# A change to a kernel

A Trainium2 kernel in raw Bass. Each change is traced through the code before it is run; then its result is given, and at the end why.

## The inputs

From the reference program:

~~~python
D_MODEL = 2048
BATCH = 1
SEQ = 512
DEPTH = 1
DEC_BATCH = 8
DEC_SEQ = 4
PAST_LEN = 1024
PAGE_SIZE = 128
N_HEADS = 8
N_KV_HEADS = 2
GQA = N_HEADS // N_KV_HEADS
HEAD_DIM = 128
ATTN_W = N_HEADS * HEAD_DIM
KV_W = N_KV_HEADS * HEAD_DIM
GATE_COLS = 3 * N_HEADS
BLOCK_CMP = 32
STRIDE_CMP = 16
CMP_HID = 256
SEL_BLOCK = 64
TOP_N = 16
WINDOW = 512
Q_BLOCK = 128
CONV_CH = D_MODEL - ATTN_W
CONV_W = 31
IN_COLS = ATTN_W + 6 * KV_W + GATE_COLS + 2 * CONV_CH
D_FF = 5632
FFN_CONV_W = 3
N_MEM = 256
MEM_HEADS = 4
MEM_HEAD_DIM = 128
MEM_W = MEM_HEADS * MEM_HEAD_DIM
ATTN_SCALE = HEAD_DIM ** -0.5
MEM_SCALE = MEM_HEAD_DIM ** -0.5
EPS = 1e-6
kernel_name = 'hymba_nsa_conformer_step'
~~~

The reference program's inputs, by name, type and shape:

~~~text
x_prompt: float32 [1, 512, 2048]
x_sample: float32 [8, 4, 2048]
cache_k_cmp: float32 [1, 80, 128, 2, 128]
cache_v_cmp: float32 [1, 80, 128, 2, 128]
cache_k_sel: float32 [1, 80, 128, 2, 128]
cache_v_sel: float32 [1, 80, 128, 2, 128]
cache_k_win: float32 [1, 8, 512, 2, 128]
cache_v_win: float32 [1, 8, 512, 2, 128]
state_conv: float32 [1, 8, 30, 1024]
state_ffn_conv: float32 [1, 8, 2, 5632]
cache_mem_k: float32 [1, 8, 256, 4, 128]
cache_mem_v: float32 [1, 8, 256, 4, 128]
page_table: int32 [8, 8]
mem_prompt: float32 [1, 256, 2048]
norm_mix_g: float32 [1, 2048]
w_in: float32 [1, 2048, 4632]
b_gate: float32 [1, 24]
cmp_k_pe: float32 [1, 32, 128]
cmp_k_w1: float32 [1, 4096, 256]
cmp_k_b1: float32 [1, 256]
cmp_k_w2: float32 [1, 256, 128]
cmp_v_pe: float32 [1, 32, 128]
cmp_v_w1: float32 [1, 4096, 256]
cmp_v_b1: float32 [1, 256]
cmp_v_w2: float32 [1, 256, 128]
conv_w: float32 [1, 31, 1024]
conv_b: float32 [1, 1024]
conv_ln_g: float32 [1, 1024]
conv_ln_b: float32 [1, 1024]
grp_norm_attn_g: float32 [1, 1024]
grp_norm_conv_g: float32 [1, 1024]
w_out: float32 [1, 2048, 2048]
norm_mem_g: float32 [1, 2048]
mem_norm_g: float32 [1, 2048]
w_mq: float32 [1, 2048, 512]
w_mk: float32 [1, 2048, 512]
w_mv: float32 [1, 2048, 512]
w_mo: float32 [1, 512, 2048]
norm_ffn_g: float32 [1, 2048]
w_ffn_gate: float32 [1, 2048, 5632]
w_ffn_up: float32 [1, 2048, 5632]
ffn_conv_w: float32 [1, 3, 5632]
ffn_conv_b: float32 [1, 5632]
w_ffn_down: float32 [1, 5632, 2048]
norm_final_g: float32 [2048]
~~~

## The kernel

This version passes the check below. Parts that the changes do not touch are left out, as marked.

~~~python
from contextlib import ExitStack
import numpy as np
import concourse.bass as bass
from concourse import mybir
F32 = mybir.dt.float32
I32 = mybir.dt.int32
ALU = mybir.AluOpType
ACT = mybir.ActivationFunctionType
AX_X = mybir.AxisListType.X
ds = bass.ds
P = 128
D = 2048
KT = D // P
SEQ = 512
NB, NT = 8, 4
SAMP = NB * NT
TOK = SEQ + SAMP
HALF = TOK // 2
QB = SEQ // P
HEADS, KV, GQA, DH = 8, 2, 4, 128
ATT = HEADS * DH
KVW = KV * DH
# ... lines 23 to 32 left out
PAST, PAGE = 1024, 128
PAGES = PAST // PAGE
BLK, STR, HID = 32, 16, 256
HT = HID // P
CHUNKS = PAST // STR
NC_S = CHUNKS - 1
NC_P = SEQ // STR - 1
# ... lines 40 to 46 left out
SEG = 4 * KV
T_Q, T_KC, T_VC, T_KS, T_VS, T_KW, T_VW = 0, 8, 10, 12, 14, 16, 18
N_QKV = 20
# ... lines 50 to 53 left out
def constants():
# ... lines 55 to 62 left out
    end = np.arange(NC_P) * STR + BLK - 1
# ... lines 64 to 71 left out
    at, cols = {}, 0
    for n, a in parts.items():
        at[n] = (cols, cols + a.shape[1])
# ... lines 75 to 79 left out
class Chain:
    def __init__(self, eng, sem, base=0):
        self.eng, self.sem, self.n = eng, sem, base
    def tick(self, ins):
        ins.then_inc(self.sem, 1)
        self.n = self.n + 1
# ... lines 86 to 90 left out
def hybrid_step(nc, A, O):
    _, CONST_AT, _ = constants()
    NCONST = max(b for _, b in CONST_AT.values())
    with ExitStack() as ctx:
        def sb(name, shape, dt=F32):
            return ctx.enter_context(nc.sbuf_tensor(name, shape, dt))
        def sem(name):
            return ctx.enter_context(nc.semaphore(name))
        XR = sb("xT_region_b", [P, 2 * KT * TOK + 32])
        XT = XR[:, 0:KT * TOK].rearrange("p (a b) -> p a b", a=KT)
        RB = XR[:, KT * TOK + 32:]
        SPILL = nc.dram_tensor("residual_spill", (P, KT * TOK), F32, kind="Internal").ap()
        RC = sb("region_c", [P, N_QKV * TOK])
        RF = sb("region_f", [P, KT * TOK])
# ... lines 105 to 110 left out
        CMPP = sb("cmpp", [P, 68])
# ... lines 112 to 121 left out
        PTB = sb("page_table", [1, NB * PAGES], I32)
        PS = ctx.enter_context(nc.psum_tensor("ps", [P, 8, 512], F32))
        def cst(name, rows=P):
# ... lines 125 to 132 left out
        def flat(t, off, *shape, rows=P):
            n = int(np.prod(shape))
            v = t[0:rows, off:off + n]
            names = "abcd"[:len(shape)]
            if len(shape) == 1:
                return v
            return v.rearrange(f"p ({' '.join(names)}) -> p {' '.join(names)}", **dict(zip(names, shape)))
        def ring(k, *shape):
            return flat(RING[:, :, :].rearrange("p a b -> p (a b)"), k, *shape)
# ... lines 142 to 144 left out
        C = flat(RC, 0, N_QKV, TOK)
        MIX = flat(RF, 0, KT, TOK)
        PAIR = [PS[:, 2 * j:2 * j + 2, 0:HALF] for j in range(4)]
# ... lines 148 to 156 left out
        PROD = flat(RF, 1920 + CT * (PREV + SAMP), NB, NT, CW)
        SELG = flat(RF, 3408, GQA, P, rows=SAMP)
        WG = flat(RF, 8 * TOK - KT * GATES, KT, GATES)
        GT = flat(VT[:, :, :, :].rearrange("p a b c -> p (a b c)"), 0, TOK, rows=GATES)
        KVR = [flat(RF, 512 * s, 4, DH) for s in range(3)]
        PAIRS = SEG * CHUNKS // 2
        WIDE = PAIRS + KV * (SEQ // STR // 2) + 1
        KX = [flat(XR, 0, STR, 2, WIDE), flat(XR, STR * 2 * WIDE, STR, 2, PAIRS)]
        EXA = EX[:, :, :].rearrange("p a b -> p (a b)")
        SUMR = [EXA[:, HID * s:HID * (s + 1)] for s in range(3)]
        NEXT = SEG * (CHUNKS // 2 - 1)
        NEXTW = NEXT + KV * (SEQ // STR // 2 - 1)
        DIFR = [EXA[:, 3 * HID + NEXTW * s:3 * HID + NEXTW * (s + 1)] for s in range(3)]
        HIDS = flat(RC, T_VS * TOK, HT, SEG * NC_S)
        HIDP = flat(RC, T_KC * TOK, HT, KV * NC_P)
# ... lines 172 to 176 left out
        PGS = [flat(RF, 2304 + 1024 * s, 4, KVW) for s in range(2)]
# ... lines 178 to 183 left out
        s_gain = [sem("gained_by_act"), sem("gained_by_dve")]
        s_xsq = sem("first_squares_ready")
# ... lines 186 to 193 left out
        s_tr = sem("transposed")
# ... lines 195 to 215 left out
        s_spread = sem("gates_spread")
        s_out = sem("stored")
# ... lines 218 to 224 stand in the diff
            jobs[name] = total
            total += n
        def end_of(name):
            names = list(jobs)
            k = names.index(name)
            return jobs[names[k + 1]] if k + 1 < len(names) else total
        def turned(eng, upto):
            for p in range(2):
                if (upto + 1 - p) // 2:
                    eng.wait_ge(s_te[p], (upto + 1 - p) // 2)
# ... lines 235 to 250 left out
        ROOTS = {n: k - (k > 1) for n, (k, _, _) in NRM.items()}
        HBASE, c = {}, 0
        for name, n in (("mix", 16), ("gconv", 8), ("gattn", 8), ("mem", 16), ("ffn", 16)):
            HBASE[name] = c
# ... lines 255 to 261 stand in the diff
            for l in range(STR):
                if l % 2 == 0 and p_ < 3:
                    PAGE_AT[8 * p_ + 8 + l // 2] = c
# ... lines 265 to 268 left out
        W2_AT[3] = c
# ... lines 270 to 273 left out
        def kv_stored(kk):
            return 16 * sum(kv_stores(j) for j in range(kk) if j % 3 == kk % 3)
        SQ = [EX[:, k, 0:TOK] for k in range(2)]
        def bank(k):
            return PS[:, 6 + k % 2, :]
# ... lines 279 to 289 left out
        def state_job(k):
            m = k - jobs["state"]
# ... lines 292 to 302 stand in the diff
        def gsmp_job(k):
            return [(GSMP[:, :, :].rearrange("p k j -> p (k j)"), bank(k)[:, 0:6])]
# ... lines 305 to 308 left out
        def ucap_job(k):
            which, m = divmod(k - jobs["ucap"], 2)
            n = PREV if which == 0 else SAMP
            return [(UR[which][0:n, m * 512:m * 512 + 512], bank(k)[0:n, :])]
        def page_job(step, kv):
            b, pg4 = divmod(step % 8, 2)
            at = (b * KV + kv) * (CHUNKS // 2) + pg4 * 16
            return [(KX[step // 8 % 2][:, :, :, at:at + 16], bank(PAGE_AT[step] + kv).rearrange("p (m e l) -> p l e m", e=2, l=STR))]
        def w2_job(p_, n):
            kind, half = divmod(p_, 2)
            src = bank(W2_AT[p_] + n)
            if kind == 0:
                if n:
                    return [(KC[:, 2 * SEG * NC_S:2 * SEG * NC_S + KV * NC_P], src[:, 0:KV * NC_P])]
                return [(KC[:, half * SEG * NC_S:(half + 1) * SEG * NC_S], src[:, 0:SEG * NC_S])]
            if n == 2:
                return [(VCP[0:NC_P], src[0:NC_P, 0:KV * DH].rearrange("p (s d) -> p s d", s=KV))]
            return [(VC[0:NC_S, half * SEG + 4 * n:half * SEG + 4 * n + 4, :], src[0:NC_S].rearrange("p (s d) -> p s d", s=4))]
# ... lines 327 to 331 left out
        for kv, qb in UNITS:
# ... lines 333 to 353 left out
        s_fir = sem("cmp_operands_ready")
# ... lines 355 to 358 left out
        s_sp = sem("residual_spilled")
        s_xb = sem("residual_back")
        s_kst = [sem(f"kv_rows_stored{k}") for k in range(3)]
        s_ge = sem("cmp_gelu")
        s_pg = [sem(f"pages_loaded{k}") for k in range(2)]
        s_ptb = sem("page_table_loaded")
        QA = flat(RB, 0, KV, P)
        QP = flat(RB, 256, KV, NB, P)
        KTS = [flat(RB, 2304 + 2048 * s, 2048) for s in range(1)]
        PSS = flat(RB, 4352, KV, 1056)
        PSW = flat(RB, 6464, KV, 544)
        PSC = flat(RB, 7552, KV, 2, NC_S)
        PTS = ring(4096, KV, 15, P)
        PCT = flat(RB, 7808, KV, P)
        IMP = flat(RB, 8064, KV, N_SEL)
# ... lines 374 to 382 stand in the diff
        s_vwin = [sem(f"window_values_loaded{k}") for k in range(2)]
# ... lines 384 to 387 left out
        s_kt = sem("sample_keys_used")
# ... lines 389 to 427 left out
        AT = flat(RC, 0, 8, TOK)
# ... lines 429 to 477 left out
        def mem_job(k):
# ... lines 479 to 487 left out
            if k < end_of("ms"):
# ... lines 489 to 494 stand in the diff
                dst = PTS[0:NC_S, kv, 14, :] if gated else PCT[0:NC_S, kv, :]
                return [(dst, bank(k)[0:NC_S, 0:P])]
            if k < end_of("s_win"):
                b, kv = divmod(k - jobs["s_win"], 2)
# ... lines 499 to 506 stand in the diff
                         bank(k)[:, b % 4 * 32 + b % 2 * 16:][:, 0:16].rearrange("p (g t) -> p g t", g=GQA))
                        for b in range(4 * quarter, 4 * quarter + 4)]
            kv, m = divmod(k - jobs["s_p"], 4)
# ... lines 510 to 540 left out
        def steps(eng, n, body, peel=False):
# ... lines 542 to 547 left out
        def _(sp):
# ... lines 549 to 568 left out
            for k, kind in enumerate("kv"):
                sp.dma_start(CMPR[34 * k:34 * k + BLK, :], A[f"cmp_{kind}_pe"][0]).then_inc(s_rows, 16)
                sp.dma_start(CMPR[34 * k + BLK:34 * k + 34, :],
                             A[f"cmp_{kind}_b1"].rearrange("o (f p) -> (o f) p", p=P)).then_inc(s_rows, 16)
                sp.dma_start(W2[:, k, :, :], A[f"cmp_{kind}_w2"][0].rearrange("(f p) d -> p f d", p=P)).then_inc(s_w2, 16)
# ... lines 574 to 578 left out
            sp.dma_start(PTB[:, :], A["page_table"].rearrange("b n -> (b n)").rearrange("(o n) -> o n", o=1)).then_inc(s_ptb, 16)
            glu_slabs(0, 2, 4)
            turned(sp, end_of("x"))
            sp.dma_start(SPILL, XR[:, 0:KT * TOK]).then_inc(s_sp, 16)
            with sp.Fori(1, 4) as i:
                glu_slabs(i)
            with sp.Fori(0, 5) as i:
                for j in range(4):
                    sp.wait_ge(s_used[j], i + SGR["qkv"])
                    sp.dma_start(RING[:, j, :].rearrange("p (t n) -> p t n", t=KT),
                                 w_tiles(w_in)[:, :, ds(i * 512 + j * P, P)]).then_inc(s_slab[j], 16)
# ... lines 590 to 593 left out
            def w1_slab(kind, j):
                sp.wait_ge(s_used[j], SGR["w1k"] + kind)
                w1 = A[f"cmp_{'kv'[kind]}_w1"][0].rearrange("(l p) f -> p l f", p=P)
                sp.dma_start(RING[:, j, :].rearrange("p (l f) -> p l f", l=8), w1[:, 8 * j:8 * j + 8, :]).then_inc(s_slab[j], 16)
            for step in range(32):
                p_, r = divmod(step, 8)
                b, pg4 = divmod(r, 2)
                kind, half = divmod(p_, 2)
                if step >= 2:
                    sp.wait_ge(s_tr, PAGE_AT[step - 2] + 2)
                for k in range(4):
                    at = (half * 4 + b) * PAGES + pg4 * 4 + k
                    page = sp.value_load(PTB[0:1, at:at + 1], min_val=0, max_val=79)
# ... lines 607 to 614 stand in the diff
                if step == 25:
                    w1_slab(1, 1)
                    w1_slab(1, 3)
            sp.wait_ge(s_pv, 8)
            for b in range(NB):
# ... lines 620 to 631 stand in the diff
                elif b == 1:
                    sp.wait_ge(s_kt, 2 * NB)
                else:
                    sp.wait_ge(s_so, b - 1)
                for k in range(PAGES if b == 0 else PAGES // 2):
                    page = sp.value_load(PTB[0:1, b * PAGES + k:b * PAGES + k + 1], min_val=0, max_val=79)
                    sp.dma_start(VSEL[b % 2][:, k * KVW:(k + 1) * KVW],
                                 A["cache_v_sel"][0, ds(page, 1)].rearrange("o t k d -> (o t) (k d)")).then_inc(s_vsel[b % 2], 16)
# ... lines 640 to 685 left out
            for f0, n, gu, gd in ffn_plan:
# ... lines 687 to 698 left out
                rows = w_dn[f0 * P:(f0 + n) * P, :].rearrange("(m j p) n -> p j m n", j=2, p=P)
# ... lines 700 to 712 left out
        def _(pe):
            def tr_bank(k):
                if k >= 2:
                    pe.wait_ge(s_te[k % 2], k // 2)
            def turn(dst, src):
                n = src.shape[0]
                return pe.transpose(dst, src, IDENT[0:n, 0:n])
# ... lines 720 to 733 left out
            def norm_sum(name, src=None, at=0):
                _, base, n = NRM[name]
# ... lines 736 to 840 left out
            def first_group():
                for j in range(4):
# ... lines 843 to 848 left out
                    for kt in range(KT):
                        if j == 0:
                            pe.wait_ge(s_gain[kt % 2], kt // 2 + 1)
# ... lines 852 to 874 left out
                    tile(j, KT, lambda kt: w[:, kt, :], hrhs(HTL)).then_inc(s_used[j], 1)
# ... lines 876 to 881 stand in the diff
                    tr_bank(k)
                    for tt in range(5):
                        n = P if tt < 4 else SAMP
                        ins = turn(bank(k)[0:n, tt * GATES:(tt + 1) * GATES], GT[:, tt * P:tt * P + n])
# ... lines 886 to 907 left out
                if g == 2:
                    norm_sum("lnvar", at=6)
                if g >= 3:
# ... lines 911 to 917 stand in the diff
                        ins.then_inc(s_tr, 1)
                if g == 3:
                    turned(pe, jobs["kvtok"] + 5)
                    norm_sum("gconv", at=6)
            def bank_clear(g):
                if g == 0:
                    turned(pe, end_of("gate"))
                if g == 1:
                    pe.wait_ge(s_mu, 1)
# ... lines 927 to 933 stand in the diff
                    pe.wait_ge(s_ps[j], PGR["qkv"] + g)
# ... lines 935 to 937 left out
                    tile(j, KT, lambda kt: w[:, kt, :], hrhs(HTL)).then_inc(s_used[j], 1)
# ... lines 939 to 954 stand in the diff
                for n in range(W2N[p_]):
                    k = W2_AT[p_] + n
                    tr_bank(k)
# ... lines 958 to 968 left out
                    else:
                        for kv in range(KV):
                            for f in range(HT):
                                mm = pe.matmul(bank(k)[0:NC_P, kv * DH:(kv + 1) * DH], HIDP[:, f, kv * NC_P:(kv + 1) * NC_P],
                                               W2[:, 1, f, :], start=(f == 0), stop=(f == 1))
                    mm.then_inc(s_tr, 1)
# ... lines 975 to 981 stand in the diff
                kind, half = divmod(p_, 2)
                later = NEXT if half else NEXTW
                for l in range(STR):
                    g = p_ * STR + l
                    for j in (l // 8, 2 + l // 8):
                        pe.wait_ge(s_slab[j], 16 * (SGR["w1k"] + kind + 1))
                    pe.wait_ge(s_fir, g + 1)
                    first, last = l == 0, l == STR - 1
                    for f in range(HT):
                        c = slice(f * P, (f + 1) * P)
                        for r in ((0, 1, 2), (2, 1, 0))[f]:
                            if p_ and first:
                                pe.wait_ge(*((s_my, 2 * p_ - 1 + f), (s_yy, 4 * p_ - 3 + 2 * f), (s_yy, 4 * p_ - 2 + 2 * f))[r])
                            lhs = (SUMR[g % 3][:, c], w1[:, l, c], w1[:, STR + l, c])[r]
                            rhs = (KX[half][:, l, 1, :], KX[half][:, l, 0, :], DIFR[g % 3][:, 0:later])[r]
                            mm = pe.matmul(PS[:, 3 * f + r, 0:rhs.shape[1]], lhs, rhs, start=first, stop=last)
                            if f and r and half and l % 8 == 7:
                                mm.then_inc(s_used[l // 8 + 2 * (r - 1)], 1)
                    mm.then_inc(s_lu, 1)
                    if l % 2 == 0 and p_ < 3:
                        page_turn(8 * p_ + 8 + l // 2)
# ... lines 1003 to 1005 left out
            def scores(u):
# ... lines 1007 to 1010 left out
                at = 2 * SEG * NC_S + kv * NC_P
# ... lines 1012 to 1015 left out
                for h in range(GQA):
# ... lines 1017 to 1021 left out
                    pe.matmul(PS[:, 2 * (s % 2) + 1, 0:n], q, C[:, T_KS + kv, 0:n], start=True, stop=True).then_inc(s_sc, 1)
# ... lines 1023 to 1051 left out
            for kv in range(KV):
                for b in range(NB):
                    at = (b * KV + kv) * NC_S
                    pe.matmul(PS[:, kv, 0:NC_S], QP[:, kv, b, :], KC[:, at:at + NC_S], start=(b == 0), stop=(b == NB - 1))
                pe.matmul(PS[:, kv, 64:96], QA[:, kv, :], C[:, T_KS + kv, SEQ:TOK], start=True, stop=True)
                pe.matmul(PS[:, kv, 96:128], QA[:, kv, :], C[:, T_KW + kv, SEQ:TOK], start=True, stop=True).then_inc(s_s1, 1)
            for kv in range(KV):
                pe.wait_ge(s_ss_, 1)
                for gated in range(2):
                    k = jobs["s_cmp"] + 2 * kv + gated
                    tr_bank(k)
                    turn(bank(k)[0:NC_S, 0:P], PSC[:, kv, gated, :]).then_inc(s_tr, 1)
# ... lines 1064 to 1069 left out
            def rows_turned(quarter):
                pe.wait_ge(s_sor, quarter + 1)
                for kv in range(KV):
                    k = jobs["s_o"] + 2 * quarter + kv
                    tr_bank(k)
                    turn(bank(k)[:, 0:P], SOUT[:, quarter, kv * DH:(kv + 1) * DH]).then_inc(s_tr, 1)
            kt_win = KTS[0].rearrange("p (s k t) -> p s k t", s=2, k=2)
            for b in range(NB + 1):
                if b < NB:
                    pe.wait_ge(s_sraw[b % 2], 16 * (b // 2 + 1))
# ... lines 1080 to 1085 left out
                if b:
                    turned(pe, jobs["s_win"] + 2 * b)
                    for kv in range(KV):
# ... lines 1089 to 1110 stand in the diff
                    k = jobs["s_p"] + 4 * kv + m
                    tr_bank(k)
# ... lines 1113 to 1240 left out
            for b in range(NB):
                pe.wait_ge(s_vmr[b % 2], 16 * (b // 2 + 1))
                for h in range(MH):
                    at = h * SAMP + b * NT
# ... lines 1245 to 1274 left out
            for f0, n, gu, gd in ffn_plan:
# ... lines 1276 to 1279 left out
                at, last = AT[:, 0:n, :].rearrange("p (m j) t -> p j m t", j=2), 7 * ((f0 + n) // 2 - 1)
# ... lines 1281 to 1287 left out
                for i in range(4):
# ... lines 1289 to 1295 left out
                    first, end, _ = late_turned(i)
# ... lines 1297 to 1308 left out
            rows = [P] * 4 + [SAMP]
# ... lines 1310 to 1319 left out
        def _(act):
            def turned_tile(k, job):
                if k % 2 == 0:
                    act.wait_ge(s_tr, k + 1)
                    for dst, src in job(k):
                        ins = act.activation(dst, src, ACT.Copy)
                    ins.then_inc(s_te[0], 1)
# ... lines 1327 to 1334 left out
            def squares(name, src, ready, pair=0):
                _, base, n = NRM[name]
# ... lines 1337 to 1360 left out
            for kt in range(0, KT, 2):
                act.activation(HTL[:, kt, :], XT[:, kt, :], ACT.Copy, scale=VEC[:, kt, 0:1]).then_inc(s_gain[0], 1)
            for kt in range(KT):
                if kt >= 3:
                    act.wait_ge(s_xad, kt - 2)
                act.activation(SQ[kt % 2] if kt else SG[:, :], XT[:, kt, :], ACT.Square).then_inc(s_xsq, 1)
# ... lines 1367 to 1385 left out
            with act.Fori(1, 4) as i:
# ... lines 1387 to 1396 stand in the diff
                    if g == 4 and j == 0:
                        act.wait_ge(s_ust, 16 * (1 + NB))
                    act.activation(halves(C[:, 4 * g + j, :]), PAIR[j], ACT.Copy).then_inc(s_ps[j], 1)
                    if j == 0:
                        if g == 0:
                            turned_tiles("gate", gate_job)
                        if g == 1:
                            turned_tiles("ucap", ucap_job)
                            turned_tiles("gsmp", gsmp_job)
                        if g == 2:
                            squares("lnvar", lambda kt: MIX[:, CT + kt, :], lambda kt: act.wait_ge(s_mu, kt + 1), pair=3)
                        if g >= 3:
# ... lines 1409 to 1422 stand in the diff
                        act.wait_ge(s_kst[r], kv_stored(15 + r))
# ... lines 1424 to 1431 stand in the diff
                for l in range(STR):
                    if l % 2 == 0 and p_ < 3:
                        pages_turned(8 * p_ + 8 + l // 2)
# ... lines 1435 to 1437 left out
                act.wait_ge(s_lu, STR * (p_ + 1))
                for f in range(HT):
                    act.activation(HOD[f][:, 0:width], PS[:, 3 * f, 0:width], ACT.Copy).then_inc(s_my, 1)
                if p_:
                    act.wait_ge(s_tr, W2_AT[p_ - 1] + W2N[p_ - 1])
                for f in range(HT):
                    act.wait_ge(s_yy, 4 * p_ + 2 * f + 2)
                    if half == 0:
                        act.wait_ge(s_cb, 2 * kind + f + 1)
# ... lines 1447 to 1475 left out
            act.wait_ge(s_smx, 1)
# ... lines 1477 to 1492 stand in the diff
                               accum_out=SSM[:, 2 + kv:3 + kv]).then_inc(s_se, 1)
# ... lines 1494 to 1496 left out
            for b in range(1, NB):
# ... lines 1498 to 1500 left out
                if b == 1:
                    act.wait_ge(s_kt, 2 * NB)
                else:
                    act.wait_ge(s_so, b - 1)
                for k in range(PAGES // 2, PAGES):
                    page = act.value_load(PTB[0:1, b * PAGES + k:b * PAGES + k + 1], min_val=0, max_val=79)
                    act.dma_start(VSEL[b % 2][:, k * KVW:(k + 1) * KVW],
                                  A["cache_v_sel"][0, ds(page, 1)].rearrange("o t k d -> (o t) (k d)")).then_inc(s_vsel[b % 2], 16)
# ... lines 1509 to 1574 left out
            for f0, n, gu, gd in ffn_plan:
# ... lines 1576 to 1600 left out
                for i in range(4):
# ... lines 1602 to 1607 left out
                    first, end, job = late_turned(i)
# ... lines 1609 to 1621 left out
        def _(dve):
            own = Chain(dve, s_dv)
            def turned_tile(k, job):
                if k % 2 == 1:
                    dve.wait_ge(s_tr, k + 1)
                    for dst, src in job(k):
                        ins = dve.tensor_copy(dst, src)
                    ins.then_inc(s_te[1], 1)
# ... lines 1630 to 1722 left out
            def conv_tiles(i):
                loop = Chain(dve, s_cvl, i * STEPS)
                for t in range(2):
# ... lines 1726 to 1730 left out
                    first, second = PAIR[2 * t][:, 0, :], PAIR[2 * t][:, 1, :]
# ... lines 1732 to 1740 left out
                    dve.tensor_copy(UC[:, ds(ct, 1), 0:PREV].rearrange("p o t -> p (o t)"), E[:, SEQ:SEQ + PREV]).then_inc(s_ps[2 * t], 1)
                    dve.tensor_copy(UC[:, ds(ct, 1), PREV:].rearrange("p o (b t) -> p (o b) t", b=NB), S[:, :, PREV:]).then_inc(s_ps[2 * t + 1], 1)
# ... lines 1743 to 1755 left out
                    dve.tensor_copy(MIX[:, ds(ct + CT, 1), HALF:].rearrange("p o t -> p (o t)"), RS[:, HALF:TOK]).then_inc(s_cv, 1)
            conv_tiles(0)
            with dve.Fori(1, 4) as i:
# ... lines 1759 to 1765 stand in the diff
            turned_tiles("gate", gate_job)
            turned_tiles("ucap", ucap_job)
            turned_tiles("gsmp", gsmp_job)
            dve.wait_ge(s_ss, NRM["lnmu"][1] + CT)
            own.step(dve.tensor_scalar(halves(RS[:, :]), PAIR[3], 1.0 / CCH, None, ALU.mult))
            for kt in range(CT):
                dve.tensor_tensor(MIX[:, CT + kt, :], MIX[:, CT + kt, :], RS[:, :], ALU.subtract).then_inc(s_mu, 1)
# ... lines 1773 to 1776 left out
                                         op0=ALU.mult, op1=ALU.mult).then_inc(s_yl, 1)
            dve.wait_ge(s_yl, CT)
# ... lines 1779 to 1795 stand in the diff
                    own.tick(dve.tensor_copy(KX[0][:, :, :, at:at + 16],
# ... lines 1797 to 1802 stand in the diff
                g, kx = p_ * STR + l, KX[half]
                if l == 0:
                    turned(dve, PAGE_AT[8 * p_ + 7] + 2)
                    own.wait()
                for j in (l // 8, 2 + l // 8):
                    dve.wait_ge(s_slab[j], 16 * (SGR["w1k"] + kind + 1))
                if g >= 3:
                    dve.wait_ge(s_lu, g - 2)
                for segs, n, at, to in ((SEG, CHUNKS // 2, 0, 0), (KV, SEQ // STR // 2, PAIRS, NEXT))[:1 if half else 2]:
                    even, odd = [kx[:, l, j, at:at + segs * n].rearrange("p (s n) -> p s n", s=segs) for j in range(2)]
                    own.tick(dve.tensor_tensor(DIFR[g % 3][:, to:to + segs * (n - 1)].rearrange("p (s n) -> p s n", s=segs),
                                               even[:, :, 1:n], odd[:, :, 0:n - 1], ALU.subtract))
                read = own.n
                own.tick(dve.tensor_tensor(SUMR[g % 3], w1[:, l, :], w1[:, STR + l, :], ALU.add))
                dve.wait_ge(s_dv, read)
                dve.tensor_tensor(kx[:, l, 0, :], kx[:, l, 0, :], kx[:, l, 1, :], ALU.subtract).then_inc(s_fir, 1)
            def outputs_summed(p_):
                kind, half = divmod(p_, 2)
                width = PAIRS if half else WIDE
                dve.wait_ge(s_lu, STR * (p_ + 1))
                for f in range(HT):
# ... lines 1824 to 1832 left out
                if half == 0:
# ... lines 1834 to 1836 left out
                    own.wait()
                    for f in range(HT):
# ... lines 1839 to 1847 stand in the diff
                    operands(0, 0)
                    operands(0, 1)
# ... lines 1850 to 1970 left out
            for b in range(NB):
                if b >= 2:
                    dve.wait_ge(s_kt, b - 1)
                for k in range(jobs["s_win"] + 2 * b, jobs["s_win"] + 2 * b + 2):
                    turned_tile(k, s_job)
            dve.wait_ge(s_kt, NB)
            for kv in range(KV):
# ... lines 1978 to 1984 stand in the diff
            dve.wait_ge(s_imr, 2)
# ... lines 1986 to 2008 left out
            for quarter in range(2):
                dve.wait_ge(s_so, 4 * quarter + 4)
                dve.tensor_copy(SOUT[:, quarter, :], PS[:, quarter, 0:KVW]).then_inc(s_sor, 1)
# ... lines 2012 to 2015 left out
            dve.tensor_tensor(OTS[0], b12, b11, ALU.subtract).then_inc(s_osum, 1)
# ... lines 2017 to 2020 left out
            dve.tensor_tensor(OTS[1], b22, OTS[0], ALU.subtract).then_inc(s_osum, 1)
            dve.tensor_tensor(b12, b22, b12, ALU.subtract).then_inc(s_osum, 1)
            dve.wait_ge(s_osum, 2)
            dve.tensor_tensor(OTS[2], b21, OTS[1], ALU.subtract).then_inc(s_osum, 1)
# ... lines 2025 to 2124 left out
            for f0, n, gu, gd in ffn_plan:
# ... lines 2126 to 2193 left out
                for i in range(4):
# ... lines 2195 to 2198 left out
                    first, end, job = late_turned(i)
# ... lines 2200 to 2220 left out
        def _(pool):
# ... lines 2222 to 2227 left out
            turned(pool, end_of("ucap"))
            store(O[8][0, 0], UR[0][0:PREV, :], s_ust)
            for b in range(NB):
# ... lines 2231 to 2237 stand in the diff
                        store(O[2 + t][0, 0, tt * P:(tt + 1) * P], rows, s_kst[kk % 3])
                    elif m < 2:
                        store(O[12 + t][0].rearrange("b t k d -> (b t) k d"), rows[0:SAMP], s_kst[kk % 3])
# ... lines 2241 to 2244 left out
            pool.wait_ge(s_sp, 16)
            pool.dma_start(XR[:, 0:KT * TOK], SPILL).then_inc(s_xb, 16)
# ... lines 2247 to 2262 left out
            for s in range(3):
                pool.wait_ge(s_kst[s], kv_stored(15 + s))
# ... lines 2265 to 2274 left out
def kernel(**inputs):
# ... lines 2276 to 2278 left out
    consts, _, gate_rows = constants()
    given = {n: np.ascontiguousarray(inputs[n]) for n in _INS}
    given["consts"], given["gate_rows"] = consts, gate_rows
    arrays, A = {}, {}
    for n, a in given.items():
        arrays[f"in_{n}"] = a
        A[n] = nc.dram_tensor(f"in_{n}", a.shape, mybir.dt.from_np(a.dtype), kind="ExternalInput").ap()
# ... lines 2286 to 2289 left out
~~~

## The check

Each version is built for the chip and then run in the instruction-level simulator with its race detector on. The run must end, and the outputs must be finite and agree with the reference within bounds. A version can fail by a data race, a semaphore race, a deadlock, NaN or inf, wrong values, a read of memory that it has not written, or a refusal by the build. The simulator fills memory that was never written with NaN and refuses most reads of bytes that still belong to an earlier tile.

## Change 1, to the kernel above

~~~diff
--- before.py
+++ after.py
@@ -218,7 +218,7 @@
         s_pool = sem("pool_own")
         jobs, total = {}, 0
         for name, n in (("x", 20), ("vec", 1), ("conv", 1), ("state", 4), ("cmpp", 1),
-                        ("gate", 1), ("ucap", 4), ("gsmp", 1), ("kvtok", 15), ("cmp", 72), ("attn", 48),
+                        ("gate", 1), ("ucap", 4), ("gsmp", 1), ("kvtok", 10), ("pages", 12), ("kvlast", 5), ("cmp", 60), ("attn", 48),
                         ("s_cmp", 4), ("s_win", 2 * NB), ("s_sel", 4 * NB), ("s_p", 8), ("s_o", 4),
                         ("memr", 8), ("memk", 2), ("mp", 8), ("ms", 2 * NB), ("msp", 1),
                         ("ffp", 2), ("ffs", 11), ("y", 15)):
@@ -255,7 +255,9 @@
             c += n
         W2N = (2, 1, 3, 2)
         PAGE_AT, W2_AT, c = {}, {}, jobs["cmp"]
-        for step in range(8):
+        for step in range(6):
+            PAGE_AT[step] = jobs["pages"] + 2 * step
+        for step in (6, 7):
             PAGE_AT[step] = c
             c += 2
         for p_ in range(4):
@@ -292,11 +294,14 @@
             return [(STT[:, 2 * m:2 * m + 2, :], bank(k)[:, 0:480].rearrange("p (a t) -> p a t", a=2))]
         def cmpp_job(k):
             return [(CMPP[:, :], bank(k)[:, 0:68])]
+        def kv_at(kk):
+            return jobs["kvtok"] + kk if kk < 10 else jobs["kvlast"] + kk - 10
         def kvtok_job(k):
-            m, tt = divmod(k - jobs["kvtok"], 5)
+            kk = k - jobs["kvtok"] if k < end_of("kvtok") else 10 + k - jobs["kvlast"]
+            m, tt = divmod(kk, 5)
             n = P if tt < 4 else SAMP
             src = bank(k).rearrange("p (a d) -> p a d", a=4)
-            out = [(KVR[(k - jobs["kvtok"]) % 3][0:n], src[0:n])]
+            out = [(KVR[kk % 3][0:n], src[0:n])]
             if m:
                 out.append((VT[0:n, tt, 2 * m - 2:2 * m, :], src[0:n, 2:4]))
             return out
@@ -374,9 +379,13 @@
         PEN = flat(RB, 8100, KV, 16)
         SEQL = flat(RB, 8140, KV, 2, 14)
         SOUT = flat(RB, 4352, 2, KVW)
-        SRAW = [ring(2048 * s, 2048) for s in range(2)]
         WRAW = [ring(2048 * s, 4, KVW) for s in range(2)]
         s_sraw = [sem(f"sample_rows_loaded{k}") for k in range(2)]
+        s_skey = [sem(f"sample_key_pages_loaded{k}") for k in range(3)]
+        def key_page(b, k):
+            slot = (b + 2) % 3
+            at = 2048 * slot + k * KVW
+            return ring(at + (128 if slot == 2 and k == 7 else 0), KVW)
         VSEL = [ring(0, 2048), KTS[0]]
         VWIN = [ring(2048 + 1024 * s, 4, KVW) for s in range(2)]
         s_vsel = [sem(f"sample_values_loaded{k}") for k in range(2)]
@@ -489,6 +498,17 @@
                 b, tt = divmod(k - jobs["ms"], 2)
                 return [(KMS[b % 2][:, :, tt * P:(tt + 1) * P], bank(k).rearrange("p (a t) -> p a t", a=4))]
             return [(PMST.rearrange("p a b -> p (a b)"), bank(k)[:, 0:256])]
+        def turned_keys(b):
+            return PSS[:, :, 0:PAST] if b % 2 else KTS[0].rearrange("p (k t) -> p k t", k=2)
+        def key_pages(eng, b, first, end):
+            if b in (1, 2):
+                eng.wait_ge(s_tr, jobs["s_win"] + 2 * (NB - 2 + b))
+            if b >= 3:
+                eng.wait_ge(s_tr, jobs["s_sel"] + 4 * (b - 2))
+            for k in range(first, end):
+                page = eng.value_load(PTB[0:1, b * PAGES + k:b * PAGES + k + 1], min_val=0, max_val=79)
+                eng.dma_start(key_page(b, k),
+                              A["cache_k_sel"][0, ds(page, 1)].rearrange("o t k d -> (o t) (k d)")).then_inc(s_skey[(b + 2) % 3], 16)
         def s_job(k):
             if k < end_of("s_cmp"):
                 kv, gated = divmod(k - jobs["s_cmp"], 2)
@@ -499,8 +519,8 @@
                 return [(KTS[0].rearrange("p (s k t) -> p s k t", s=2, k=2)[:, b % 2, kv, :], bank(k))]
             if k < end_of("s_sel"):
                 r, h = divmod(k - jobs["s_sel"], 2)
-                kv = r % 2
-                return [(KTS[0].rearrange("p (k h t) -> p k h t", k=2, h=2)[:, kv, h, :], bank(k))]
+                b, kv = divmod(r, 2)
+                return [(turned_keys(b)[:, kv, 512 * h:512 * (h + 1)], bank(k))]
             if k >= jobs["s_o"]:
                 quarter, kv = divmod(k - jobs["s_o"], 2)
                 return [(C[:, kv * GQA:(kv + 1) * GQA, SEQ + b * NT:SEQ + (b + 1) * NT],
@@ -607,8 +627,12 @@
                     sp.dma_start(PGS[step % 2][:, k, :],
                                  A[f"cache_{'kv'[kind]}_cmp"][0][ds(page, 1)].rearrange("o t k d -> (o t) (k d)")).then_inc(s_pg[step % 2], 16)
                 if step == 1:
-                    for j in (0, 2, 1, 3):
-                        w1_slab(0, j)
+                    w1_slab(0, 0)
+                    w1_slab(0, 1)
+                if step == 3:
+                    w1_slab(0, 2)
+                if step == 5:
+                    w1_slab(0, 3)
                 if step == 21:
                     w1_slab(1, 0)
                     w1_slab(1, 2)
@@ -620,12 +644,10 @@
                 if b >= 2:
                     sp.wait_ge(s_tr, jobs["s_win"] + 2 * (b - 1))
                 sp.dma_start(WRAW[b % 2], A["cache_k_win"][0, b].rearrange("(t p) k d -> p t (k d)", p=P)).then_inc(s_sraw[b % 2], 16)
-            for b in range(NB):
-                sp.wait_ge(s_tr, jobs["s_win"] + 2 * (NB - 1 + (b > 0)) if b < 2 else jobs["s_sel"] + 4 * (b - 1))
-                for k in range(PAGES):
-                    page = sp.value_load(PTB[0:1, b * PAGES + k:b * PAGES + k + 1], min_val=0, max_val=79)
-                    sp.dma_start(SRAW[b % 2][:, k * KVW:(k + 1) * KVW],
-                                 A["cache_k_sel"][0, ds(page, 1)].rearrange("o t k d -> (o t) (k d)")).then_inc(s_sraw[b % 2], 16)
+                if b == 1:
+                    key_pages(sp, 0, 0, PAGES // 2)
+            for b in range(1, NB):
+                key_pages(sp, b, 0, PAGES // 2)
             for b in range(NB):
                 if b == 0:
                     sp.wait_ge(s_tr, end_of("s_sel"))
@@ -876,6 +898,14 @@
             first_group()
             with pe.Fori(1, 4) as i:
                 glu_group(i)
+            def page_turn(step):
+                pe.wait_ge(s_pg[step % 2], 64 * (step // 2 + 1))
+                for kv in range(KV):
+                    k = PAGE_AT[step] + kv
+                    tr_bank(k)
+                    for a in range(4):
+                        ins = turn(bank(k)[:, a * P:(a + 1) * P], PGS[step % 2][:, a, kv * DH:(kv + 1) * DH])
+                    ins.then_inc(s_tr, 1)
             def beside_qkv(g):
                 if g == 0:
                     k = jobs["gate"]
@@ -911,7 +941,7 @@
                     for tt in range(5):
                         n = P if tt < 4 else SAMP
                         m = g - 3
-                        k = jobs["kvtok"] + 5 * m + tt
+                        k = kv_at(5 * m + tt)
                         tr_bank(k)
                         for a in range(4):
                             ins = turn(bank(k)[0:n, a * P:(a + 1) * P], C[:, T_KC + 4 * m + a, tt * P:tt * P + n])
@@ -927,7 +957,7 @@
                 if g == 2 or g == 3:
                     pe.wait_ge(s_rt, g)
                 if g == 4:
-                    turned(pe, jobs["kvtok"] + 10)
+                    turned(pe, end_of("pages"))
             for g in range(5):
                 for j in range(4):
                     pe.wait_ge(s_slab[j], 16 * (SGR["qkv"] + g + 1))
@@ -939,16 +969,11 @@
                     if j == 0:
                         pe.wait_ge(s_ps[3], PGR["qkv"] + g)
                         beside_qkv(g)
+                    if g == 4 and j < 3:
+                        page_turn(2 * j)
+                        page_turn(2 * j + 1)
             pe.wait_ge(s_ps[3], PGR["out"])
             beside_qkv(5)
-            def page_turn(step):
-                pe.wait_ge(s_pg[step % 2], 64 * (step // 2 + 1))
-                for kv in range(KV):
-                    k = PAGE_AT[step] + kv
-                    tr_bank(k)
-                    for a in range(4):
-                        ins = turn(bank(k)[:, a * P:(a + 1) * P], PGS[step % 2][:, a, kv * DH:(kv + 1) * DH])
-                    ins.then_inc(s_tr, 1)
             def second_layer(p_):
                 kind, half = divmod(p_, 2)
                 pe.wait_ge(s_ge, p_ + 1)
@@ -975,7 +1000,7 @@
             for j in range(3):
                 pe.wait_ge(s_ps[j], PGR["out"])
             pe.wait_ge(s_w2, 32)
-            for step in range(8):
+            for step in (6, 7):
                 page_turn(step)
             w1 = RING[:, :, :].rearrange("p a (l f) -> p (a l) f", l=8)
             for p_ in range(4):
@@ -1089,22 +1114,23 @@
                         mm = pe.matmul(PS[:, 4 + kv, :], QP[:, kv, b - 1, :], kt_win[:, (b - 1) % 2, kv, :], start=(b == 1), stop=(b == NB))
                     mm.then_inc(s_kt, 1)
             pe.wait_ge(s_imr, 2)
-            kt_sel = KTS[0].rearrange("p (k h t) -> p k h t", k=2, h=2)
-            for b in range(NB):
-                pe.wait_ge(s_sraw[b % 2], 16 * 4 + 128 * (b // 2 + 1))
-                for kv in range(KV):
-                    for h in range(2):
-                        k = jobs["s_sel"] + 4 * b + 2 * kv + h
-                        tr_bank(k)
-                        for a in range(4):
-                            at = (4 * h + a) * KVW + kv * DH
-                            ins = turn(bank(k)[:, a * P:(a + 1) * P], SRAW[b % 2][:, at:at + DH])
-                        ins.then_inc(s_tr, 1)
-                turned(pe, jobs["s_sel"] + 4 * (b + 1))
-                for kv in range(KV):
-                    for h in range(2):
-                        mm = pe.matmul(PS[:, 2 * kv + h, :], QP[:, kv, b, :], kt_sel[:, kv, h, :], start=(b == 0), stop=(b == NB - 1))
-                mm.then_inc(s_kt, 1)
+            for b in range(NB + 1):
+                if b < NB:
+                    pe.wait_ge(s_skey[(b + 2) % 3], 128 * (b // 3 + 1))
+                    for kv in range(KV):
+                        for h in range(2):
+                            k = jobs["s_sel"] + 4 * b + 2 * kv + h
+                            tr_bank(k)
+                            for a in range(4):
+                                ins = turn(bank(k)[:, a * P:(a + 1) * P], key_page(b, 4 * h + a)[:, kv * DH:(kv + 1) * DH])
+                            ins.then_inc(s_tr, 1)
+                if b:
+                    turned(pe, jobs["s_sel"] + 4 * b)
+                    for kv in range(KV):
+                        for h in range(2):
+                            mm = pe.matmul(PS[:, 2 * kv + h, :], QP[:, kv, b - 1, :], turned_keys(b - 1)[:, kv, 512 * h:512 * (h + 1)],
+                                           start=(b == 1), stop=(b == NB))
+                    mm.then_inc(s_kt, 1)
             pe.wait_ge(s_ss_, 2)
             for kv in range(KV):
                 for m in range(4):
@@ -1387,10 +1413,13 @@
                 glu_gate(i)
             def turned_rows(m):
                 for kk in range(5 * m, 5 * m + 5):
-                    k = jobs["kvtok"] + kk
+                    k = kv_at(kk)
                     if k % 2 == 0 and kk >= 3:
                         act.wait_ge(s_kst[kk % 3], kv_stored(kk))
                     turned_tile(k, kvtok_job)
+            def pages_turned(step):
+                for kv in range(KV):
+                    turned_tile(PAGE_AT[step] + kv, lambda k: page_job(step, kv))
             for g in range(5):
                 for j in range(4):
                     act.wait_ge(s_used[j], SGR["qkv"] + 1 + g)
@@ -1409,14 +1438,17 @@
                             turned_rows(g - 3)
                         if g == 3:
                             squares("gconv", lambda kt: MIX[:, CT + kt, :], lambda kt: act.wait_ge(s_y, kt + 1), pair=3)
+                    if g == 4 and j < 3:
+                        if j == 0:
+                            act.wait_ge(s_gain[1], KT // 2)
+                            act.wait_ge(s_sp, 16)
+                        pages_turned(2 * j)
+                        pages_turned(2 * j + 1)
                     if g == 2 and j == 2:
                         for kt in range(CT):
                             act.wait_ge(s_yl, kt + 1)
                             act.activation(MIX[:, CT + kt, :], MIX[:, CT + kt, :], ACT.Silu, bias=CONVP[:, kt, 33:34]).then_inc(s_y, 1)
             turned_rows(2)
-            def pages_turned(step):
-                for kv in range(KV):
-                    turned_tile(PAGE_AT[step] + kv, lambda k: page_job(step, kv))
             def outputs(p_):
                 if p_ == 2:
                     for r in range(3):
@@ -1424,8 +1456,7 @@
                 for n in range(W2N[p_]):
                     turned_tile(W2_AT[p_] + n, lambda k: w2_job(p_, n))
             act.wait_ge(s_h, HBASE["gattn"])
-            act.wait_ge(s_sp, 16)
-            for step in range(8):
+            for step in (6, 7):
                 pages_turned(step)
             for p_ in range(4):
                 kind, half = divmod(p_, 2)
@@ -1477,16 +1508,22 @@
             for kv in range(KV):
                 act.activation(PSC[:, kv, 0, :], PSC[:, kv, 0, :], ACT.Exp, bias=SNM[:, kv:kv + 1], scale=SCALE,
                                accum_out=SSM[:, kv:kv + 1]).then_inc(s_se, 1)
+            key_pages(act, 0, PAGES // 2, PAGES)
             turned_tiles("s_cmp", s_job)
             for b in range(NB):
                 if b >= 2:
                     act.wait_ge(s_kt, b - 1)
                 for k in range(jobs["s_win"] + 2 * b, jobs["s_win"] + 2 * b + 2):
                     turned_tile(k, s_job)
+            key_pages(act, 1, PAGES // 2, PAGES)
+            key_pages(act, 2, PAGES // 2, PAGES)
             for b in range(NB):
-                act.wait_ge(s_kt, NB + b)
+                if b != 1:
+                    act.wait_ge(s_kt, NB + max(b - 1, 0))
                 for k in range(jobs["s_sel"] + 4 * b, jobs["s_sel"] + 4 * b + 4):
                     turned_tile(k, s_job)
+                if b + 3 < NB:
+                    key_pages(act, b + 3, PAGES // 2, PAGES)
             act.wait_ge(s_smx, 2)
             for kv in range(KV):
                 act.activation(PSS[:, kv, :], PSS[:, kv, :], ACT.Exp, bias=SNM[:, 2 + kv:3 + kv], scale=SCALE,
@@ -1759,7 +1796,7 @@
                 conv_tiles(i)
             def turned_rows(m):
                 for kk in range(5 * m, 5 * m + 5):
-                    k = jobs["kvtok"] + kk
+                    k = kv_at(kk)
                     if k % 2 == 1 and kk >= 3:
                         dve.wait_ge(s_kst[kk % 3], kv_stored(kk))
                     turned_tile(k, kvtok_job)
@@ -1779,17 +1816,9 @@
             turned_rows(0)
             inverse_root()
             normed(CT, lambda kt: MIX[:, CT + kt, :], lambda kt: MIX[:, CT + kt, :], lambda kt: CONVP[:, kt, 34:35])
-            turned_rows(1)
-            turned_rows(2)
             def pages_turned(step):
                 for kv in range(KV):
                     turned_tile(PAGE_AT[step] + kv, lambda k: page_job(step, kv))
-            def outputs(p_):
-                if p_ == 2:
-                    for r in range(3):
-                        dve.wait_ge(s_kst[r], kv_stored(15 + r))
-                for n in range(W2N[p_]):
-                    turned_tile(W2_AT[p_] + n, lambda k: w2_job(p_, n))
             def prompt_rows(kind):
                 for kv in range(KV):
                     at = PAIRS + kv * 16
@@ -1797,6 +1826,20 @@
                                              C[:, T_KC + 2 * kind + kv, 0:SEQ].rearrange("p (m e l) -> p l e m", e=2, l=STR)))
                 for j in range(2):
                     own.tick(dve.tensor_copy(KX[0][:, :, j, WIDE - 1], CMPP[:, 34 * kind + STR * j:34 * kind + STR * (j + 1)]))
+            turned_rows(1)
+            dve.wait_ge(s_gain[0], KT // 2)
+            dve.wait_ge(s_xsq, KT)
+            dve.wait_ge(s_sp, 16)
+            for step in range(6):
+                pages_turned(step)
+            prompt_rows(0)
+            turned_rows(2)
+            def outputs(p_):
+                if p_ == 2:
+                    for r in range(3):
+                        dve.wait_ge(s_kst[r], kv_stored(15 + r))
+                for n in range(W2N[p_]):
+                    turned_tile(W2_AT[p_] + n, lambda k: w2_job(p_, n))
             w1 = RING[:, :, :].rearrange("p a (l f) -> p (a l) f", l=8)
             def operands(p_, l):
                 kind, half = divmod(p_, 2)
@@ -1839,9 +1882,7 @@
                         at = 34 * kind + BLK + f
                         dve.tensor_tensor(BIAS[:, f:f + 1], HEV[f][:, WIDE - 1:WIDE], CMPP[:, at:at + 1], ALU.add).then_inc(s_cb, 1)
             dve.wait_ge(s_h, HBASE["gattn"])
-            dve.wait_ge(s_sp, 16)
-            prompt_rows(0)
-            for step in range(8):
+            for step in (6, 7):
                 pages_turned(step)
             for p_ in range(4):
                 if p_ == 0:
@@ -1978,7 +2019,8 @@
                 own.tick(dve.tensor_tensor_reduce(PSW[:, kv, 0:WIN], PS[:, 4 + kv, :], cst("mask")[:, 0:WIN], 1.0, NEG, ALU.add, ALU.max,
                                                   SMW[:, kv, 0:1]))
             for b in range(NB):
-                dve.wait_ge(s_kt, NB + b)
+                if b > 1:
+                    dve.wait_ge(s_kt, NB + b - 1)
                 for k in range(jobs["s_sel"] + 4 * b, jobs["s_sel"] + 4 * b + 4):
                     turned_tile(k, s_job)
             dve.wait_ge(s_kt, 2 * NB)
@@ -2231,7 +2273,7 @@
                 store(O[18][0, b, PREV - NT:PREV, :], UR[1][b * NT:(b + 1) * NT, :], s_ust)
             for kk in range(15):
                 m, tt = divmod(kk, 5)
-                turned(pool, jobs["kvtok"] + kk + 1)
+                turned(pool, kv_at(kk) + 1)
                 for half in range(2):
                     t, rows = 2 * m + half, KVR[kk % 3][:, 2 * half:2 * half + 2, :]
                     if tt < 4:
~~~

### Trace

1. Hunks in order.
 - Job table: `kvtok` 15 becomes `kvtok` 10, `pages` 12, `kvlast` 5; `cmp` goes 72 to 60.
 - `PAGE_AT`: steps 0–5 move into `pages`.
 - `kv_at`/`kvtok_job` renumber; KVR slot is `kk % 3`.
 - `SRAW` goes; `s_skey[3]` and `key_page` (RING, three slots) arrive.
 - `turned_keys` (KTS[0] or PSS) and `key_pages` (DMA) are new; `s_job` follows.
 - SP: w1 slabs spread over steps 1, 3, 5; key pages shared with ACT.
 - PE: `page_turn` for steps 0–5 moves inside qkv group 4; `bank_clear(4)` waits for `end_of("pages")`; the selected-key loop is staggered by one.
 - ACT: pages 0–5 after the j = 0, 1, 2 copies of group 4; half of the key DMAs; waits on `s_kt` change.
 - DVE: pages 0–5 and `prompt_rows(0)` before `turned_rows(2)`; `s_kt` waits change.
 - Pool: `kv_at(kk) + 1`.

2. Numbering. Jobs before kvtok: 20+1+1+4+1+1+4+1 = 33. kvtok is 33–42, pages 43–54, kvlast 55–59, cmp 60–119. In cmp: steps 6 and 7 take 4, W2N takes 8, steps 8–31 take 48, total 60. The sum 10+12+5+60 = 87 equals 15+72. PE emits 38–42 in `beside_qkv(4)`, 43–54 around j = 0..2, 55–59 in `beside_qkv(5)`. ACT takes the even and DVE the odd jobs in that same order. Consistent.

3. PSUM banks. Do page turns collide with the group's tiles? PAIR[3] is banks 6 and 7, which `bank(k)` also uses. Before turns, PE waits `s_ps[3] >= PGR["qkv"] + g`; `bank_clear(4)` requires all 55 earlier jobs to be copied out. Its call line is left out; as printed, the condition covers jobs up to 54.

4. Can SP and PE lock each other? SP issues pages 0 and 1, then slabs 0 and 1 wait for `s_used[0]` and `s_used[1]` of group 4. PE does tile 0, turns steps 0 and 1 (both loaded), then tile 1. SP then loads 2 and 3 (their waits, `PAGE_AT[0]+2` = 45 and 47, are met), PE turns them, and tile 2 frees slab 2. Steps 4 and 5 follow, then slab 3 after tile 3. No cycle in the printed lines; lines 590–593 are unseen.

5. Which bytes do page jobs 0–5 write? `page_job` writes `KX[0]`, which is `flat(XR, 0, STR, 2, WIDE)`. PAIRS = 8*64/2 = 256, and WIDE = 256 + 2*16 + 1 = 289. KX[0] spans 16*2*289 = 9248 words. XT ends at 16*544 = 8704, and RB begins at 8736. So KX[0] reaches words 0–511 of RB, in row l = 15.
 Step 0, kv 0: at = 0. Row l = 15, j = 1 starts at 15*578 + 289 = 8959, so words 8959–8974 are written, that is RB 223–238. Step 5, kv 1: at = (2*2+1)*32+16 = 176, j = 1 gives 9135–9150, RB 399–414; j = 0 gives 8846–8861, RB 110–125.

6. What lives in RB while group 4 runs? HTL's definition is left out, so its place has to be bounded. HTL holds KT tiles of TOK columns, 8704 words, written by `act.activation(HTL[:, kt, :], XT[:, kt, :], ...)` and read by `tile(j, KT, lambda kt: w[:, kt, :], hrhs(HTL))` in every qkv tile.
 It cannot be XT, since XT is still squared and spilled. It cannot be RC, whose 20 tiles C fills through group 4. It cannot be RF, whose upper half holds the conv results in `MIX[:, CT + kt, :]`. RING has 4*2048 = 8192 words, too few, and holds weights.
 Could it be a tensor of its own? XR 17440 + RC 10880 + RF 8704 + RING 8192 = 45216 words. Usable SBUF on trn2, per the Trainium skill's page "SBUF — State Buffer", is about 208 KiB, or about 53,200 words; about 8,000 remain, less than 8704 even before VT, W2 and EX. RB has 17440 - 8736 = 8704 words, exactly HTL's size. HTL therefore fills RB, and tile kt = 0 covers RB 0–543.

7. Is the write to RB ordered after PE's last read of HTL? PE issues tile j = 0 of group 4, then turns steps 0 and 1, then tiles 1, 2, 3, each reading all of HTL. DVE's waits before its copies are `s_gain[0]`, `s_xsq`, `s_sp` and `s_tr >= 44`. The first three cover writers of HTL and readers or the spill of XT. The last covers only PE work before the turn. ACT's are `s_used[0]`, `s_gain[1]`, `s_sp` and `s_tr`; none says tiles 1–3 have read HTL.
 DVE job 43 is kv 0 of step 0, and writes RB 223–238 once `s_tr` is 44, while PE goes on to the turns. Nothing makes tiles 1–3 wait on that copy in a way that would help: they need the old HTL values, and `bank_clear(4)` even places all the copies before tile 3.

8. What stood there before? The old code ran `for step in range(8): pages_turned(step)` after all of qkv: PE waited `s_ps[3] >= PGR["out"]`, did `beside_qkv(5)`, and only then turned pages. `s_tr` at the first page thus implied that all HTL reads were over. The move removes exactly that order. The new waits protect XT, which is words 0–8703, but not the overhang into RB.

9. `prompt_rows(0)` adds more: columns 256–288 at l = 15, j = 0 are words 8926–8958, RB 190–222, and at j = 1 RB 479–511. It runs on DVE after job 53, with no wait for tile 3. Same exposure.

10. Key slots. b = 0 uses slot 2, b = 1 slot 0, b = 2 slot 1. Eight pages give 128, matching `128 * (b // 3 + 1)`. b = 1 waits `s_win + 14` (WRAW[0] last read at b = 6), b = 2 waits +16, b = 3 waits `s_sel + 4`. Slot 2, k = 7 would start at 5888, on PTS[0, 14] (5888–6015); the added 128 puts it at 6016–6271. PTS[1, 14] is 7808–7935, clear.

11. Turned keys. b = 0 into KTS[0] waits `s_kt >= 8`; b = 1 goes to PSS 4352–6463 beside it; b = 2 waits 9, after batch 0's matmuls; b = 7 waits 14, after batch 5's. The score copies into PSS wait `s_kt >= 16`. These close.

12. Weighing. The selected-key half holds together. The early page turns write KX[0]'s last row into words that HTL occupies while PE still has qkv tiles 1, 2 and 3 to read. The access pairs are unordered for tile 1, and for tile 3 the overwrite is certain, so values would be wrong as well. The race detector should meet the unordered write against the matmul reads first. The remaining doubt is HTL's unseen definition, which the size count leaves little room for. Forecast: a data race.

Verdict before the run: it fails with a data race (chance of passing: 10 in 100).

### Result

The version failed with a data race.

~~~text
RaceCondition: Single-core race (core 0)
WRITE(xT_region_b) without proper synchronization with prior op READ(xT_region_b) which is PE instruction #1341, but this WRITE is only synchronized with PE instructions through #1336.
Prior Instruction I-4864 :  PE Matmult wait:S[psum_pair_read1]>=8 out=[dt.float32@ps_set+1024:[[4096, 128], [1, 272]]] in=[dt.float32@xT_region_b_set+8736:[[17440, 128], [1, 272]], dt.float32@weight_ring_set+2048:[[8192, 128], [1, 128]]] start_tensor_calc=True stop_tensor_calc=False tile_size=(128, 128) tile_position=(0, 0) 
Current Instruction I-14029 : DVE TensorCopy wait:S[transposed]>=46 out=[dt.float32@xT_region_b_set+16:[[17440, 128], [289, 32], [1, 16]]] in=[dt.float32@ps_set+3584:[[4096, 128], [1, 16], [16, 2], [32, 16]]]  update:S[turned_by_dve]++1
~~~

## Trying a fix

Steps 5 to 7 found it. DVE's `transposed>=46` write at +16 is job 45, step 1, kv 0; its last row meets PE's `xT_region_b`+8736 read, tile j = 1 of group 4. Row 15 must wait elsewhere until `turned_rows(2)`; so must `prompt_rows(0)` (step 9).

~~~diff
--- before.py
+++ after.py
@@ -319,5 +319,11 @@
             b, pg4 = divmod(step % 8, 2)
             at = (b * KV + kv) * (CHUNKS // 2) + pg4 * 16
-            return [(KX[step // 8 % 2][:, :, :, at:at + 16], bank(PAGE_AT[step] + kv).rearrange("p (m e l) -> p l e m", e=2, l=STR))]
+            kx = KX[step // 8 % 2]
+            src = bank(PAGE_AT[step] + kv).rearrange("p (m e l) -> p l e m", e=2, l=STR)
+            if step < 6:
+                q = at // 16
+                return [(kx[:, 0:STR - 1, :, at:at + 16], src[:, 0:STR - 1, :, :]),
+                        (kx[:, q:q + 1, :, PAIRS - 16:PAIRS], src[:, STR - 1:STR, :, :])]
+            return [(kx[:, :, :, at:at + 16], src)]
         def w2_job(p_, n):
             kind, half = divmod(p_, 2)
@@ -1833,6 +1839,10 @@
             for step in range(6):
                 pages_turned(step)
+            turned_rows(2)
+            turned(dve, end_of("pages"))
+            own.tick(dve.tensor_copy(KX[0][:, STR - 1, :, 0:PAIRS - 64].rearrange("p j (q n) -> p q j n", n=16),
+                                     KX[0][:, 0:12, :, PAIRS - 16:PAIRS]))
+            own.wait()
             prompt_rows(0)
-            turned_rows(2)
             def outputs(p_):
                 if p_ == 2:
~~~

Early writes now end at word 8669, before RB. Row 15 is parked in columns 240 to 255 of rows 0 to 11, unused until DVE's job 63. DVE moves it after `s_tr >= 60`, past every qkv tile, and after both engines' page copies; `own.wait()` protects the parked source from job 63. Prompt rows follow. No space is added. Left-out uses of `s_dv`, and a hidden fault in the selected-key half, remain risks; passing is likely. Chance of passing: 77 in 100.

The patched version passed the check.

The run confirms that the early page copies no longer disturb HTL and that later stages agree with the reference; the patched version was not run on a chip. It cures the fault. "Early writes now end at word 8669" is an upper bound: the last is 14\*578 + 480 = 8572. `own.wait()` protecting the parked source rests on a left-out definition. `prompt_rows(0)` runs behind `turned_rows(2)` again, and that move was not tested alone.

## Why change 1 failed

A write through a view laid over live data must be ordered after every remaining read of the words that this write touches. `s_gain[0]`, `s_xsq` and `s_sp` cover uses of XT, and `s_gain[0]` also ACT's writes of HTL, but none covers PE's reads of HTL; before the change, `s_tr` at the first page implied the end of all qkv tiles.

A chip would compute wrong values (not run). `tr_bank(45)` waits `s_te[1]` >= 22, so job 43's write to RB 223–238 lands before tile 1 reads HTL. The rule comes from the message and code; the Trainium skill's page "Trainium Architecture — The Big Picture" adds that engines synchronize only through semaphores.

The trace in hindsight. Steps 5 to 8 decided it: the overhang of `KX[0]`, HTL placed in RB, and DVE's missing wait. Step 6 inferred HTL's place from a size count because its definition is left out; the message's read at +8736, where RB begins, bears it out.

Step 7 is false where it says of ACT's waits "none says tiles 1–3 have read HTL". ACT's loop waits `s_used[j]` for each j, so steps 2 and 3 follow tile 1, and steps 4 and 5 follow tile 2. Only tile 3 is uncovered throughout. Before these copies DVE has no wait on group 4's `s_used`, but on both engines the `s_tr` waits for steps 2 to 5 cover the same tiles, because PE turns those pages after tile 1 or tile 2. The copies of steps 0 and 1 still have no wait for tiles 1 to 3, so the finding stands.

Step 12 is too broad where it calls the pairs unordered for tile 1. `tr_bank(45)` and `tr_bank(46)` make PE wait for the copies of jobs 43 and 44, so those overwrites come before tile 1 for certain; only the copies of jobs 45 and 46 are unordered against it.

To carry over. When copies into a reused region move ahead of an engine's remaining reads, compute the last word of the new view against every neighbour in that region, and check the waits for each neighbour's readers as well as for the buffer being replaced.
